# A change to a kernel

A Trainium2 kernel in raw Bass. Each change is traced through the code before it is run; then its result is given, and at the end why.

## The inputs

From the reference program:

~~~python
D_MODEL = 1024
BATCH = 1
SEQ = 512
DEPTH = 1
DEC_BATCH = 8
DEC_SEQ = 8
PAST_LEN = 256
PAGE_SIZE = 128
N_HEADS = 8
N_KV = 2
GROUP = N_HEADS // N_KV
HEAD_DIM = 64
ATTN_W = N_HEADS * HEAD_DIM
KV_W = N_KV * HEAD_DIM
CMP_LEN = 32
CMP_STRIDE = 16
SEL_LEN = 64
N_SEL = 8
WINDOW = 512
Q_BLOCK = 128
FORCE_BONUS = 1000.0
CONV_CH = D_MODEL // 2
CONV_WIDTH = 31
D_FF = 2816
FFN_CONV_WIDTH = 3
IN_W = ATTN_W + 6 * KV_W + 3 * N_HEADS + 2 * CONV_CH + 2 * D_MODEL
EPS = 1e-6
NEG = -1e30
TINY = 1e-30
kernel_name = "nsa_conformer_gated_hybrid_step"
~~~

The reference program's inputs, by name, type and shape:

~~~text
x_prompt: float32 [1, 512, 1024]
x_sample: float32 [8, 8, 1024]
cache_kv: float32 [1, 20, 128, 4, 2, 64]
state_kv_win: float32 [1, 8, 256, 2, 2, 64]
state_conv: float32 [1, 8, 30, 512]
state_ffn: float32 [1, 8, 2, 5632]
page_table: int32 [8, 2]
norm_mix_pre: float32 [1, 1024]
norm_mix_post: float32 [1, 1024]
norm_ffn_pre: float32 [1, 1024]
norm_ffn_post: float32 [1, 1024]
w_in: float32 [1, 1024, 4376]
w_phi_k: float32 [1, 2048, 64]
b_phi_k: float32 [1, 64]
w_phi_v: float32 [1, 2048, 64]
b_phi_v: float32 [1, 64]
w_attn_out: float32 [1, 512, 1024]
conv_w: float32 [1, 31, 512]
conv_b: float32 [1, 512]
conv_ln_g: float32 [1, 512]
conv_ln_b: float32 [1, 512]
w_conv_out: float32 [1, 512, 1024]
w_out: float32 [1, 1024, 1024]
w_up: float32 [1, 1024, 5632]
ffn_conv_w: float32 [1, 3, 5632]
ffn_conv_b: float32 [1, 5632]
w_down: float32 [1, 2816, 1024]
~~~

## The kernel

This version passes the check below. Parts that the changes do not touch are left out, as marked.

~~~python
from contextlib import ExitStack
import concourse.bass as bass
from concourse import mybir
F32 = mybir.dt.float32
F32R = mybir.dt.float32r
BF16 = mybir.dt.bfloat16
I32 = mybir.dt.int32
ALU = mybir.AluOpType
ACT = mybir.ActivationFunctionType
AX = mybir.AxisListType
P = 128
D = 1024
KT = D // P
SEQ = 512
DB, DT = 8, 8
NS = DB * DT
NT = SEQ + NS
TT = 5
HALF = NT // 2
PAST = 256
PAGE = 128
NPG = DB * PAST // PAGE
HEADS, KVH, G, HD = 8, 2, 4, 64
CL, CS = 32, 16
NCP = (SEQ - CL) // CS + 1
NCS = (PAST + DT - CL) // CS + 1
CC_T = SEQ + DB * PAST
NCALL = (CC_T - CL) // CS + 1
CH = 512
CT = CH // P
# ... lines 31 to 34 left out
FF = 2816
FT = FF // P
FW = 3
UEXT = 2 + SEQ + DB * (2 + DT)
CEXT = UEXT - 2
# ... lines 40 to 58 left out
S_KV = S_GLU + 2 * CT
S_Q = S_KV + 6
# ... lines 61 to 63 left out
S_MRG = S_G0 + KT
S_OUT = S_MRG + KT
S_UP = S_OUT + KT
S_DOWN = S_UP + 2 * FT
S_END = S_DOWN + FT
KV_SLOT = (2, 3, 0, 4, 1, 5)
S_CMP_K = S_KV + 1
# ... lines 71 to 77 left out
AHEAD = 1
# ... lines 79 to 86 left out
UNITS = [(4 + hf, 0, g, c) for hf in range(2) for c in (0, 1, 2) for g in range(KVH)]
# ... lines 88 to 90 left out
LAST = [max(n for n, u in enumerate(UNITS) if u[0] == q) for q in range(6)]
# ... lines 92 to 94 left out
ORDER = (0, 4, 1, 2, 3)
# ... lines 96 to 111 left out
    assert done == [CW] * 3
    return plan
# ... lines 114 to 126 stand in the diff
def build_layer(nc, x_prompt, x_sample, cache_kv, state_kv_win, state_conv, state_ffn, page_table,
                g_mix_pre, g_mix_post, g_ffn_pre, g_ffn_post, w_in, w_phi_k, b_phi_k, w_phi_v, b_phi_v,
# ... lines 129 to 133 left out
    with ctx:
        base = (nc.sbuf_base + 63) // 32 * 32
        def at(name, shape, dt, col):
            return nc.alloc_sbuf_tensor_at(name, shape, dt, offset=base + 4 * col)
        A = 0
        B = A + 2 * KT * NT
        C = B + 6 * 1024
# ... lines 141 to 144 left out
        H = GK + 2 * DB * PAST
        I = H + NPG * P
        J = I + 4096 + 2 * CC_T + 2 * 768
        K = J + CT * EXT + CT * NT + 8
# ... lines 149 to 155 left out
        qT = at("qT", [P, G, NT], F32, C)
# ... lines 157 to 160 left out
        sg = at("sg", [P, NT], F32, E + 384 + 1024)
        gT = at("gT", [24, NT], F32, DD + 2 * NT)
# ... lines 163 to 169 stand in the diff
        g1 = at("g1", [P, KT, NT], F32, I)
        oh = at("oh", [P, G, NT], F32R, C)
        ol = at("ol", [P, G, NT], F32R, DD + 2 * NT)
# ... lines 173 to 205 left out
        x1 = at("x1", [P, TT, D], F32, K - TT * D)
# ... lines 207 to 211 left out
        ulast = at("ulast", [P, 2 * FT, 18], F32, U2 + 2 * CEXT + NT)
        assert U2 + 2 * CEXT + NT + 2 * FT * 18 <= K - TT * D
        fb = at("fb", [P, TT, D], F32, A)
        ustage = at("ustage", [18, 2 * FF], F32, A + 2 * KT * NT - 2 * FF)
        junk2 = at("junk2", [P, 4, D], F32, A + TT * D)
        gpost2 = at("gpost2", [P, D], F32, C + 2 * FT * NT)
        junk3 = at("junk3", [P, D], F32, C + 2 * FT * NT + D)
        used = [K]
        def small(name, shape, dt=F32):
            cols = 1
            for d in shape[1:]:
                cols *= d
            if dt == BF16:
                cols = (cols + 1) // 2
            t = at(name, shape, dt, used[0])
            used[0] += (cols + 7) // 8 * 8
            return t
        ident = small("ident", [P, P])
# ... lines 230 to 234 left out
        rselT = small("rselT", [G, P])
        rsel = small("rsel", [P, G])
        cneg = small("cneg", [P, 4, NCP])
        c01 = small("c01", [P, 4, NCP])
# ... lines 239 to 244 stand in the diff
        nmax = small("nmax", [P, NU])
        esum = small("esum", [P, NU])
        rinv = small("rinv", [P, NU])
# ... lines 248 to 254 stand in the diff
        qs = small("qs", [P, 2, P])
        cmax = small("cmax", [P, HEADS])
        csum = small("csum", [P, HEADS])
# ... lines 258 to 263 left out
        ps = ctx.enter_context(nc.psum_tensor("ps", [P, 8, 512], F32))
# ... lines 265 to 268 left out
        def sem(name):
            return ctx.enter_context(nc.semaphore(name))
        raw_in = [sem("raw_in0"), sem("raw_in1")]
        hi_done = sem("hi_done")
# ... lines 273 to 275 left out
        scv_in = sem("scv_in")
        x_in = [sem(f"x_in{i}") for i in range(TT)]
# ... lines 278 to 284 stand in the diff
        par_ok = sem("par_ok")
        scv_t = sem("scv_t")
# ... lines 287 to 295 left out
        past_ev = sem("past_ev")
# ... lines 297 to 305 left out
        cc_ok = sem("cc_ok")
# ... lines 307 to 315 left out
        cst_t = sem("cst_t")
        cst_ok = sem("cst_ok")
# ... lines 318 to 323 stand in the diff
        vc_ok = sem("vc_ok")
        rsel_ok = sem("rsel_ok")
# ... lines 326 to 334 left out
        pt_part = sem("pt_part")
        pt_ok = sem("pt_ok")
# ... lines 337 to 343 stand in the diff
        ce_ok = sem("ce_ok")
        pc_ok = sem("pc_ok")
        pct_full = sem("pct_full")
        pct_ok = sem("pct_ok")
        oh_ok = sem("oh_ok")
# ... lines 349 to 386 left out
        u_ev = [sem("u_ev0"), sem("u_ev1")]
# ... lines 388 to 394 left out
        h_ok = sem("h_ok")
        ul_t = sem("ul_t")
        ul_ev = sem("ul_ev")
        ffn_out = sem("ffn_out")
        d_ev = sem("d_ev")
        gp2_in = sem("gp2_in")
        d_tile = sem("d_tile")
        d_sq = sem("d_sq")
# ... lines 403 to 405 left out
        rs4_pre = sem("rs4_pre")
        rs4_step = sem("rs4_step")
        rs4 = sem("rs4")
        y_ok = sem("y_ok")
        y_out = sem("y_out")
# ... lines 411 to 428 left out
        whc = wh[:, :, :].rearrange("p s (k n) -> p s k n", n=512)
        wlc = wl[:, :, :].rearrange("p s (k n) -> p s k n", n=512)
# ... lines 431 to 459 left out
        def _(sp):
# ... lines 461 to 476 left out
            for r in range(G):
                s = S_Q + r
                ring_free(s)
                for g in range(KVH):
                    c0 = (g * G + r) * HD
# ... lines 482 to 501 left out
            with sp.Fori(0, FT) as i:
                for j in range(2):
# ... lines 504 to 506 left out
                    sp.wait_ge(lo_done, split)
                    sp.dma_start(rawk[:, b], w_up_v[:, :, bass.ds(c1 - P, P)]).then_inc(raw_in[b], 16)
            for half in range(2):
                for kc in range(FT // 2):
                    s = S_DOWN + half * (FT // 2) + kc
# ... lines 512 to 522 stand in the diff
            pool.dma_start(ptab[:, :], page_table.rearrange("b j -> (b j)").unsqueeze(0)).then_inc(ptab_in, 16)
            init = [0]
            def fill(t, v):
                pool.wait_ge(pool_init, init[0])
                nc.gpsimd.memset(t, v).then_inc(pool_init, 1)
                init[0] += 1
# ... lines 529 to 555 left out
            for g in range(KVH):
                rows = slice(g * HD, (g + 1) * HD)
# ... lines 558 to 560 left out
            for g in range(KVH):
                rows = slice(g * HD, (g + 1) * HD)
                select(cmpmask[rows, :], ALU.is_ge, NEG, 0, [[-DT, DB], [0, NCS]], 1)
                select(cmpmask[rows, :], ALU.is_ge, NEG, DT - 1, [[DT, DB], [0, NCS]], -1)
            fill(rselT[:, :], 1.0)
            select(rselT[:, :], ALU.is_equal, 0.0, 0, [[0, 4], [-1, G], [0, DT]], 1)
            fill(cneg[:, :, :], 0.0)
# ... lines 568 to 581 stand in the diff
            for n in range(NPG):
# ... lines 583 to 587 left out
            pool.dma_start(wins_v[:, 0:PAST, :], state_kv_win[0].rearrange("b t a g h -> b t (a g h)"))\
                .then_inc(win_out, 16)
            for j in range(2):
# ... lines 591 to 598 stand in the diff
                    pool.wait_ge(conv_3, l - 1)
                nc.gpsimd.tensor_tensor(yc[:, CT - 1, :], yc[:, CT - 1, :], cprod[:, l % 3, :], ALU.add)\
                    .then_inc(conv_3, 1)
            pool.wait_ge(gsel_ok, 1)
            for n, (q, r, g, c) in enumerate(UNITS):
# ... lines 604 to 607 left out
                nc.gpsimd.tensor_scalar(w, w, rinv[:, n:n + 1], gate, ALU.mult, ALU.mult).then_inc(scaled, 1)
                if n in LN_ADD:
# ... lines 610 to 619 left out
                    src = yc if j < 3 else lnsq
# ... lines 621 to 624 left out
            for i in range(TT):
                src = x_prompt[0, i * P:(i + 1) * P, :] if i < 4 else xs_v
                pool.dma_start(x1[0:ROWS[i], i, :], src).then_inc(x1_in, 16)
            pool.dma_start(gffn[:, :], g_ffn_pre[0].partition_broadcast(P)).then_inc(gf_in, 16)
            for m in range(KT):
                pool.wait_ge(m_mul, 2 * m + 2)
                if m >= 2:
                    pool.wait_ge(m_ok, 2 * (m - 1) + AHEAD)
# ... lines 633 to 638 stand in the diff
            with pool.Fori(0, FT) as i:
                pool.wait_ge(h_ok, 2 * i + AHEAD)
                pool.wait_ge(cv_step, 6 * i + 6 + AHEAD)
# ... lines 642 to 659 left out
        def _(act):
# ... lines 661 to 667 left out
            for vec, col in ((ffn_conv_b, P_FB), (conv_b, P_CB), (g_mix_pre, P_GPRE), (g_ffn_pre, P_GFFN),
                             (conv_ln_g, P_LNG), (conv_ln_b, P_LNB)):
                rows = vec[0].rearrange("(t p) -> t p", p=P)
# ... lines 671 to 694 left out
            for k in range(KT):
                act.wait_ge(z_full, k + 1)
# ... lines 697 to 711 stand in the diff
                nc.scalar.copy(cst[96:96 + HIST, 2, :], ps[0:HIST, 5, :]).then_inc(cst_ok, 1)
                for q, (_, nb) in enumerate(SEQ_GROUPS):
                    act.wait_ge(cst_t, q + 2)
                    nc.scalar.copy(cst[0:nb * SB_S, q, :], ps[0:nb * SB_S, (6, 7, 4)[q], :]).then_inc(cst_ok, 1)
                act.wait_ge(cst_ok, 4)
# ... lines 717 to 728 left out
            def conv_products(l0, l1):
                for l in range(l0, l1):
# ... lines 731 to 736 left out
                    for part in range(2):
                        w, src, dst = tap(CT - 1, l, part)
# ... lines 739 to 750 left out
            def past(n):
                act.wait_ge(past_t, n + 1)
                bk = 4 + n % 4
# ... lines 754 to 760 left out
            for s in range(S_G0):
# ... lines 762 to 770 left out
                elif s < S_Q:
                    nc.scalar.copy(kvT[:, KV_SLOT[s - S_KV], :], pair(e % 2)).then_inc(kv_ok, 1)
                elif s < S_GATE:
                    nc.scalar.mul(qT[:, s - S_Q, :], pair(e % 2), HD ** -0.5).then_inc(q_ok, 1)
                elif s == S_GATE:
# ... lines 776 to 781 stand in the diff
                    past(2 * s)
                    past(2 * s + 1)
                if s == S_CMP_K + 1:
# ... lines 785 to 811 left out
            def gate_out(j):
# ... lines 813 to 820 left out
                    act.wait_ge(s_full, 6)
# ... lines 822 to 827 stand in the diff
                if n < NU:
# ... lines 829 to 831 left out
                    nc.scalar.activation(probs_at[n % 4][:, 0:width(n)], ps[:, n % 3, 0:width(n)], ACT.Exp,
                                         bias=nmax[:, n:n + 1], accum_out=esum[:, n:n + 1]).then_inc(exp_ok, 1)
                m = n - 4
                if 0 <= m < NU and m % 2:
                    q, _, _, c = UNITS[m]
                    act.wait_ge(pt_full, m + 1)
                    if m >= 4:
                        act.wait_ge(pv_done, m - 3)
                    if q < 4:
                        nc.scalar.copy(pT_at[m % 4][:, 0:width(m)], ps[:, 4 + m % 2, 0:width(m)]).then_inc(pt_odd, 1)
                    elif c == 0:
                        nc.scalar.copy(pT_at[m % 4][0:DB * NCS, 0:P], ps[0:DB * NCS, 4 + m % 2, 0:P])\
                            .then_inc(pt_odd, 1)
                    else:
# ... lines 846 to 851 stand in the diff
                    if n == 2 * p + 1:
# ... lines 853 to 855 left out
                if n == 5:
                    act.wait_ge(ktok_ok, TT)
                    act.dma_start(kvs_v, ktok[0:NS, TT - 1, 0:512]).then_inc(kv_out, 16)
# ... lines 859 to 865 left out
                for h in range(2):
                    c = n - LN_SQ[h]
                    if 0 <= c < CT:
                        act.wait_ge(ln_xc, CT * h + c + 1)
                        cols = slice(h * HALF, (h + 1) * HALF)
                        nc.scalar.activation(lnsq[:, c, cols], yc[:, c, cols], ACT.Square).then_inc(ln_sq, 1)
# ... lines 872 to 874 left out
                if n == LN_SWISH:
                    for c in range(CT):
                        act.wait_ge(ln_xn, c + 1)
# ... lines 878 to 894 stand in the diff
                nc.scalar.activation(ms[:, m % 2, 0, :], g0_at[m], ACT.Sigmoid).then_inc(m_sig, 1)
            act.wait_ge(kv_out, 16 * (4 * 2 + 1 + DB))
# ... lines 897 to 902 left out
            for st in range(2, 8):
# ... lines 904 to 906 left out
                nc.scalar.copy(out_w(st)[0], raw[:, s % 2, :]).then_inc(hi_done, 1)
            def square(i, half, s_end, junk_i, done):
                if i == TT - 1:
                    act.wait_ge(low_sum, half + 1)
                elif half == 1:
                    act.wait_ge(d_tile, i + 1)
# ... lines 913 to 919 stand in the diff
                nc.scalar.copy(hb[0:NS, 3, :], pf[NS:P, 1024 * OUT_AT[4]:1024 * OUT_AT[4] + D]).then_inc(o_low, 1)
            def square_out(i):
# ... lines 922 to 926 left out
                nc.scalar.activation(hb[0:m, i, :], out_ps(i), ACT.Square, accum_out=ss[0:m, i:i + 1]).then_inc(o_sq, 1)
# ... lines 928 to 940 left out
            def z2_high(n):
                i, src, high, _ = z2_piece(n)
# ... lines 943 to 976 left out
            with act.Fori(0, FT) as i:
                for j in range(2):
# ... lines 979 to 981 left out
                    nc.scalar.copy(wh[:, b, :], raw[:, b, :]).then_inc(hi_done, 1)
                    act.wait_ge(cv_step, 6 * i + AHEAD)
                    nc.scalar.copy(u[:, j, 2:2 + SEQ], pair(j, 0, SEQ)).then_inc(u_ev[j], 1)
                    nc.scalar.copy(u[:, j, 2 + SEQ:UEXT].rearrange("p (b t) -> p b t", t=DT + 2)[:, :, 2:DT + 2],
                                   pair(j, SEQ, NT).rearrange("p (b t) -> p b t", t=DT)).then_inc(u_ev[j], 1)
                act.wait_ge(cv_step, 6 * i + 3 + AHEAD)
                nc.scalar.activation(cv[:, 0, :], cv[:, 0, :], ACT.Gelu_apprx_tanh).then_inc(act_ok, 1)
            for kc in range(FT // 2):
# ... lines 990 to 996 stand in the diff
                act.wait_ge(rs4_step, 2 * ORDER.index(i) + 2)
                m = ROWS[i]
                nc.scalar.activation(rstd[0:m, i:i + 1], ss[0:m, i:i + 1], ACT.Sqrt).then_inc(rs4, 1)
            for half in range(2):
                order = ORDER if half else range(TT)
                if half == 0:
# ... lines 1003 to 1017 stand in the diff
        @block.vector
        def _(dve):
            def lo(s):
                dve.wait_ge(hi_done, s + 1)
# ... lines 1022 to 1024 left out
            for counted in (m_ok, cv_step, h_ok):
                dve.sem_inc(counted, AHEAD)
# ... lines 1027 to 1241 left out
            for st in range(2, 8):
                s = S_OUT + st
                dve.wait_ge(hi_done, s + 1)
                high, low = out_w(st)
                nc.vector.tensor_tensor(low, raw[:, s % 2, :], high.bitcast(F32), ALU.subtract).then_inc(lo_done, 1)
            def gained(i, half, sq, out, gain, done):
# ... lines 1248 to 1254 stand in the diff
                nc.vector.tensor_scalar(ssh[:, 0, 0:4], ssh[:, 0, 0:4], 1.0 / D, EPS, ALU.mult, ALU.add)\
                    .then_inc(pre, 1)
                nc.vector.tensor_scalar(ssh[0:NS, 0, 4:5], ssh[0:NS, 0, 4:5], 1.0 / D, EPS, ALU.mult, ALU.add)\
                    .then_inc(pre, 1)
            def mean_square(i, sq, pre, step):
                m = ROWS[i]
                t = ORDER.index(i)
                dve.wait_ge(sq, TT + t + 1)
                dve.wait_ge(pre, 2)
                nc.vector.scalar_tensor_tensor(ss[0:m, i:i + 1], ssh[0:m, 1, i:i + 1], 1.0 / D, ssh[0:m, 0, i:i + 1],
# ... lines 1265 to 1277 stand in the diff
                nc.vector.tensor_scalar(ss[0:m, i:i + 1], ss[0:m, i:i + 1], 1.0 / D, EPS, ALU.mult, ALU.add)\
                    .then_inc(rs2_step, 1)
                dve.wait_ge(rs2_step, 2 * nth_out(i) - 1)
                nc.vector.reciprocal(ss[0:m, i:i + 1], ss[0:m, i:i + 1]).then_inc(rs2_step, 1)
                nc.vector.tensor_tensor(hb[0:m, i, :], out_ps(i), gpost[0:m, :], ALU.mult).then_inc(o_ev, 1)
# ... lines 1283 to 1300 left out
            def z2_low(n):
                _, src, high, low = z2_piece(n)
# ... lines 1303 to 1345 left out
            with dve.Fori(0, FT) as i:
# ... lines 1347 to 1377 left out
                nc.vector.tensor_tensor(hp[:, bass.ds(i, 1), SEQ + P:2 * NT], hs[:, 0:SEQ].unsqueeze(1),
                                        hp[:, bass.ds(i, 1), 0:SEQ].bitcast(F32), ALU.subtract).then_inc(h_ok, 1)
                nc.vector.tensor_tensor(hp[:, bass.ds(i, 1), NT:SEQ + P], hs[:, SEQ:NT].unsqueeze(1),
                                        hp[:, bass.ds(i, 1), SEQ:NT].bitcast(F32), ALU.subtract).then_inc(h_ok, 1)
            for kc in range(FT // 2):
                lo(S_DOWN + kc + 2)
# ... lines 1384 to 1390 stand in the diff
            join(0)
            for i in range(TT):
                gained(i, 0, d_sq, fb, gpost2, d_ev)
            first_half(d_sq, rs4_pre)
# ... lines 1395 to 1406 stand in the diff
                (ah, al), (bh, bl) = a, b
                nc.tensor.matmul(out, ah, bh, start=start, stop=False)
                nc.tensor.matmul(out, ah, bl, start=False, stop=False)
                return nc.tensor.matmul(out, al, bh, start=False, stop=stop)
            def tile(q, slot, k0, kn, src, m=P, view=None, halves=(0, 1)):
                for h in halves:
                    cols = slice(h * HALF, (h + 1) * HALF)
# ... lines 1414 to 1430 left out
            def turn_x(src, full, taken):
                for k in range(KT):
# ... lines 1433 to 1436 left out
                    for i in range(TT):
                        c0 = 1024 * (k % 4) + i * P
# ... lines 1439 to 1450 left out
            def past(n):
# ... lines 1452 to 1455 left out
                if n >= 4:
                    pe.wait_ge(past_ev, 3 * (n - 3))
                for j, c0 in enumerate((0, 128, 256, 512)):
# ... lines 1459 to 1484 stand in the diff
                                                 ext[:, c, c0:c0 + nb * SB_S], ident[:, :])
                    mm.then_inc(cst_t, 1)
            def kv_rows(i):
                if i == 0:
                    pe.wait_ge(kv_ok, 6)
                    pe.wait_ge(cst_ok, 4)
# ... lines 1491 to 1497 stand in the diff
                mm.then_inc(ktok_t, 1)
# ... lines 1499 to 1519 stand in the diff
                pe.wait_ge(lo_done, s + 1)
# ... lines 1521 to 1541 left out
                if s < S_KV:
                    past(2 * s)
# ... lines 1544 to 1555 stand in the diff
                    pe.wait_ge(gt_ok, 1)
# ... lines 1557 to 1561 left out
                if s == S_GSEL:
                    pe.wait_ge(const_ok, 2)
                    pe.wait_ge(gtok_ok, 2)
                    nc.tensor.transpose(ps[:, 5, 256:256 + G], rselT[:, :], ident[0:G, 0:G])
                    for hf in range(2):
                        mm = nc.tensor.matmul(ps[:, 5, 128 + 32 * hf:128 + 32 * hf + 24], rowsel[0:NS, hf, :],
# ... lines 1568 to 1574 stand in the diff
                for x in range(x0, x1):
                    t, h, k = x // 16, x // 8 % 2, x % 8
                    s = S_G0 + t
                    cols = slice(h * HALF, (h + 1) * HALF)
# ... lines 1579 to 1594 left out
            def scores(p):
# ... lines 1596 to 1600 left out
                if q < 4:
# ... lines 1602 to 1608 left out
                    for rows, bk in heads:
                        nc.tensor.matmul(ps[:, bk, w - P:w], identb[:, :], causal[:, :], start=False, stop=True)\
                            .then_inc(s_full, 1)
                    return
# ... lines 1613 to 1619 stand in the diff
                    return
                for b in range(4):
                    k0 = (4 * hf + b) * PAST
# ... lines 1623 to 1631 left out
            def turn(p):
# ... lines 1633 to 1636 left out
                for n in (2 * p, 2 * p + 1):
                    w = width(n)
                    c0 = 0
# ... lines 1640 to 1645 left out
            def values(p):
# ... lines 1647 to 1653 left out
                if q < 4:
                    cols = slice(r * P, (r + 1) * P)
# ... lines 1656 to 1688 left out
            for n in range(NU + 6):
# ... lines 1690 to 1710 left out
                for h in range(2):
                    cols = slice(h * HALF, (h + 1) * HALF)
# ... lines 1713 to 1749 left out
            conv_out(1)
# ... lines 1751 to 1769 stand in the diff
                for half in range(2):
                    for kc in range(kn // 2 - 2 * half):
                        s = s0 + half * (kn // 2) + kc
# ... lines 1773 to 1783 stand in the diff
                pe.wait_ge(lo_done, s0 + kn - 1)
                pe.wait_ge(lhs_ok, 2 * kn + AHEAD)
                tile_mm(1, kn // 2 - 2, 0)
                tile_mm(1, kn // 2 - 2, 4)
                pe.wait_ge(lo_done, s0 + kn)
                tile_mm(1, kn // 2 - 1, 4).then_inc(low_in, 1)
                tile_mm(1, kn // 2 - 1, 0).then_inc(tile_done, 1)
                for i in range(1, TT - 1):
                    tile_mm(1, kn // 2 - 2, i)
                    tile_mm(1, kn // 2 - 1, i).then_inc(tile_done, 1)
            pe.wait_ge(m_mul, 2 * KT - 2)
            def out_mm(i, kc, half):
                w = [v.rearrange("p (k n) -> p k n", n=512) for v in out_w(2 * kc + half)]
                cols = slice(half * 512, (half + 1) * 512)
                for kk in range(2):
                    k = 2 * kc + kk
                    if i == 4:
                        planes = mst[k // 4][:, k % 4, :]
# ... lines 1802 to 1861 left out
            with pe.Fori(1, FT) as i:
                for j in range(2):
                    pe.wait_ge(lo_done, 2 * i + (S_UP + j + 1))
                    pe.wait_ge(u_ev[j], 2 * i + AHEAD)
                    tile(j, (S_UP + j) % 2, 0, KT, z2).then_inc(slot_used, 1)
            def last_rows(half, kc):
# ... lines 1868 to 1883 stand in the diff
        "w_out", "w_up", "ffn_conv_w", "ffn_conv_b", "w_down"]
_OUTS = [(1, SEQ, D), (DB, DT, D), (1, 1, SEQ, 4, KVH, HD), (1, DB, DT, 4, KVH, HD), (1, 1, SEQ, 2, KVH, HD),
         (1, DB, PAST + DT, 2, KVH, HD), (1, 1, HIST, CH), (1, DB, HIST, CH), (1, 1, FW - 1, 2 * FF),
# ... lines 1887 to 1903 left out
~~~

## The check

Each version is built for the chip and then run in the instruction-level simulator with its race detector on. The run must end, and the outputs must be finite and agree with the reference within bounds. A version can fail by a data race, a semaphore race, a deadlock, NaN or inf, wrong values, a read of memory that it has not written, or a refusal by the build. The simulator fills memory that was never written with NaN and refuses most reads of bytes that still belong to an earlier tile.

## Change 1, to the kernel above

~~~diff
--- before.py
+++ after.py
@@ -114,13 +114,15 @@
 TAPS = tap_plan()
 def place(q):
     return 5 - q if q < 4 else q - 4
-FILL = [(2, 2)] * 6 + [(1, 1)] * 16 + [(2, 1), (2, 1), (2, 0)] * 2 + [(2, 2)] * 10 + [(4, 4), (2, 2), (2, 2)]
+FILL = [(2, 2)] * 6 + [(1, 1)] * 16 + [(2, 1), (2, 1), (2, 0)] * 2 + [(2, 2)] * 10 + [(4, 4), (2, 2), (0, 4)]
 def fill_at(p, place):
     x = sum(a + b for a, b in FILL[:p])
     return (x, x + FILL[p][0]) if place == 0 else (x + FILL[p][0], x + sum(FILL[p]))
 FILL_END = [min(p for p in range(len(FILL)) if fill_at(p, 1)[1] >= 8 * (j + 1)) for j in range(2 * KT)]
 assert sum(a + b for a, b in FILL) == 16 * KT and len(FILL) == NPAIR + 3
 assert all(fill_at(p, 1)[1] == 8 * (j + 1) for j, p in enumerate(FILL_END))
+DBANK = ((0, 1, 4, 5, 6), (2, 3, 7, 0, 1))
+LBANK = (2, 3, 7)
 def width(n):
     q, _, _, c = UNITS[n]
     return (q + 1) * P if q < 4 else (DB * NCS if c == 0 else PAST + NS)
@@ -163,7 +165,8 @@
         vwin = at("vwin", [P, NPG, P], F32, FV)
         kpast = at("kpast", [P, 2, DB * PAST], F32, GK)
         vsel = at("vsel", [P, NPG, P], F32, H)
-        phi = at("phi", [P, CL, P], F32, I)
+        phi = at("phi", [P, 2, CS, P], F32, I)
+        yj = at("yj", [P, KVH, CC_T // CS], F32, C + 4 * NT - KVH * CC_T // CS)
         cc = at("cc", [P, 2, CS, CC_T // CS], F32, I + 4096)
         page = at("page", [P, 2, 768], F32, I + 4096 + 2 * CC_T)
         cst = at("cst", [P, 3, CH], F32, I + 4096 + 2 * CC_T)
@@ -239,6 +242,7 @@
         mean_w = small("mean_w", [P, P])
         par = small("par", [P, P_ALL])
         bphi = small("bphi", [P, 2])
+        warm = at("warm", [P, 1], F32, used[0] - 1)
         ss = small("ss", [P, TT])
         ssh = small("ssh", [P, 2, TT])
         rstd = small("rstd", [P, TT])
@@ -248,7 +252,7 @@
         gtok = small("gtok", [P, TT, 24])
         gsel4 = small("gsel4", [P, 2, 6, G])
         gsel = small("gsel", [P, 2, 6])
-        kcmp = small("kcmp", [P, NCP + DB * NCS])
+        kcmp = small("kcmp", [P, KVH * NCP + DB * NCS])
         vcmpT = small("vcmpT", [P, NCP + DB * NCS])
         vcp = small("vcp", [NCP, P])
         vcs = small("vcs", [DB * NCS, P])
@@ -278,7 +282,7 @@
         ptab_in = sem("ptab_in")
         bphi_in = sem("bphi_in")
         page_in = [sem("page_in0"), sem("page_in1")]
-        phi_in = sem("phi_in")
+        phi_in = [sem("phi_in0"), sem("phi_in1")]
         pool_init = sem("pool_init")
         const_ok = sem("const_ok")
         par_t = sem("par_t")
@@ -318,6 +322,8 @@
         cst_out = sem("cst_out")
         kv_out = sem("kv_out")
         win_out = sem("win_out")
+        cmp_y = sem("cmp_y")
+        cmp_yo = sem("cmp_yo")
         cmp_mm = sem("cmp_mm")
         cmp_ok = sem("cmp_ok")
         vc_t = sem("vc_t")
@@ -337,7 +343,6 @@
         pt_odd = sem("pt_odd")
         pt_half = sem("pt_half")
         pv_done = sem("pv_done")
-        cs_half = sem("cs_half")
         cs_full = sem("cs_full")
         cs_step = sem("cs_step")
         ce_in = sem("ce_in")
@@ -512,11 +517,16 @@
                     ring_free(s)
                     sp.dma_start(rawc[:, s % 2], w_down_v[:, 2 * kc:2 * kc + 2, half * 512:(half + 1) * 512])\
                       .then_inc(raw_in[s % 2], 16)
-            for t, i in enumerate(ORDER):
+            for t, i in enumerate(ORDER[:-1]):
                 sp.wait_ge(y_ok, t + 1)
                 dst = y_prompt[0, i * P:(i + 1) * P, :] if i < 4 else ys_v
                 sp.dma_start(dst, x1[0:ROWS[i], i, :]).then_inc(y_out, 16)
-            sp.wait_ge(y_out, 16 * TT)
+            i = ORDER[-1]
+            for h in range(2):
+                sp.wait_ge(y_ok, TT + h)
+                cols = slice(h * 512, (h + 1) * 512)
+                sp.dma_start(y_prompt[0, i * P:(i + 1) * P, cols], x1[:, i, cols]).then_inc(y_out, 16)
+            sp.wait_ge(y_out, 16 * (TT + 1))
         @block.gpsimd
         def _(pool):
             pool.sem_inc(h_mul, AHEAD)
@@ -568,14 +578,16 @@
             select(cneg[:, :, :], ALU.is_ge, NEG, 1 - CL, [[P, 4], [-CS, NCP]], 1)
             fill(c01[:, :, :], 1.0)
             select(c01[:, :, :], ALU.is_ge, 0.0, 1 - CL, [[P, 4], [-CS, NCP]], 1)
-            fill(phi[:, :, :], 0.0)
+            fill(kcmp[:, 0:KVH * NCP], 0.0)
             pool.wait_ge(pool_init, init[0])
             nc.gpsimd.memset(mean_w[:, :], 1.0 / CH).then_inc(const_ok, 1)
-            def load_phi(w):
+            def load_phi(w, j):
+                v = w[0].rearrange("(f l h) e -> f h l e", h=HD, l=CS)
                 for g in range(KVH):
-                    pool.dma_start(phi[g * HD:(g + 1) * HD, :, g * HD:(g + 1) * HD],
-                                   w[0].rearrange("(l h) e -> h l e", h=HD)).then_inc(phi_in, 16)
-            load_phi(w_phi_k)
+                    for f in range(2):
+                        pool.dma_start(phi[g * HD:(g + 1) * HD, j, :, f * HD:(f + 1) * HD], v[f])\
+                            .then_inc(phi_in[j], 16)
+            load_phi(w_phi_k, 0)
             for g in range(KVH):
                 for q, b in enumerate((b_phi_k, b_phi_v)):
                     pool.dma_start(bphi[g * HD:(g + 1) * HD, q:q + 1], b[0].unsqueeze(1)).then_inc(bphi_in, 16)
@@ -591,8 +603,7 @@
                 pool.wait_ge(kv_ok, j + 1)
                 nc.gpsimd.tensor_copy(cc[:, j, :, 0:SEQ // CS],
                                       kvT[:, KV_SLOT[j], 0:SEQ].rearrange("p (a s) -> p s a", s=CS)).then_inc(cc_ok, 1)
-            pool.wait_ge(cmp_mm, 1)
-            load_phi(w_phi_v)
+            load_phi(w_phi_v, 1)
             for l in range(1, CW):
                 pool.wait_ge(conv_prod, 2 * (l + 1))
                 if l > 1:
@@ -633,6 +644,7 @@
                 nc.gpsimd.tensor_tensor(msum[:, m % 2, :], ms[:, m % 2, 0, :], ms[:, m % 2, 1, :], ALU.add)\
                     .then_inc(m_sum, 1)
             pool.wait_ge(slot_used, S_OUT)
+            pool.wait_ge(hi_done, S_OUT + 6)
             pool.dma_start(gpost[:, :], g_mix_post[0].partition_broadcast(P)).then_inc(gp_in, 16)
             pool.wait_ge(kv_out, 16 * (4 * 2 + 1 + DB))
             pool.dma_start(sf[:, :], state_ffn[0].rearrange("b t f -> (b t) f")).then_inc(sf_in, 16)
@@ -697,15 +709,27 @@
                 nc.scalar.activation(zh[:, k, :], pf[:, 1024 * (k % 4):1024 * (k % 4) + NT], ACT.Copy,
                                      scale=par[:, P_GPRE + k:P_GPRE + k + 1]).then_inc(zhi_ok, 1)
             def cmp_bias(j):
-                dst = (kcmp, vcmpT)[j]
                 act.wait_ge(cmp_mm, j + 1)
-                bk = 4
-                nc.scalar.activation(dst[:, 0:NCP], ps[:, bk, 0:NCP], ACT.Identity, bias=bphi[:, j:j + 1])\
-                    .then_inc(cmp_ok, 1)
+                bk, c0 = 4, 256
+                if j == 0:
+                    act.wait_ge(const_ok, 2)
+                    for g in range(KVH):
+                        rows = slice(g * HD, (g + 1) * HD)
+                        nc.scalar.activation(kcmp[rows, g * NCP:(g + 1) * NCP], ps[rows, bk, c0:c0 + NCP],
+                                             ACT.Identity, bias=bphi[rows, j:j + 1]).then_inc(cmp_ok, 1)
+                    dst = kcmp[:, KVH * NCP:]
+                else:
+                    nc.scalar.activation(vcmpT[:, 0:NCP], ps[:, bk, c0:c0 + NCP], ACT.Identity, bias=bphi[:, j:j + 1])\
+                        .then_inc(cmp_ok, 1)
+                    dst = vcmpT[:, NCP:]
+                c0 += SEQ // CS
                 nc.scalar.activation(
-                    dst[:, NCP:].rearrange("p (b n) -> p b n", n=NCS),
-                    ps[:, bk, SEQ // CS:SEQ // CS + DB * PAST // CS].rearrange("p (b n) -> p b n", b=DB)[:, :, 0:NCS],
+                    dst.rearrange("p (b n) -> p b n", n=NCS),
+                    ps[:, bk, c0:c0 + DB * PAST // CS].rearrange("p (b n) -> p b n", b=DB)[:, :, 0:NCS],
                     ACT.Identity, bias=bphi[:, j:j + 1]).then_inc(cmp_ok, 1)
+            def cmp_halves(j):
+                act.wait_ge(cmp_y, j + 1)
+                nc.scalar.copy(yj[:, :, :], ps[:, 4:6, 0:CC_T // CS]).then_inc(cmp_yo, 1)
             def state_rows_out():
                 act.wait_ge(vcopy, 2 * NPG)
                 act.wait_ge(cst_t, 1)
@@ -776,6 +800,10 @@
                     nc.scalar.activation(gT[:, :], pair(e % 2, m=24), ACT.Sigmoid).then_inc(gt_ok, 1)
                 else:
                     nc.scalar.activation(g1[:, s - S_G1, :], pair(e % 2), ACT.Sigmoid).then_inc(g1_ok, 1)
+                if s == S_CMP_K:
+                    cmp_halves(0)
+                if s == S_Q + 1:
+                    cmp_halves(1)
                 if s == S_Q + 2:
                     cmp_bias(1)
                 if s < S_KV:
@@ -822,6 +850,7 @@
                 else:
                     act.wait_ge(pv_done, LAST[5] + 1)
                 nc.scalar.copy(g0_at[t][:, (j % 2) * HALF:(j % 2 + 1) * HALF], ps[:, 3, 0:HALF]).then_inc(g0_ev, 1)
+            nc.scalar.activation(warm[:, :], ident[:, 0:1], ACT.Exp)
             act.wait_ge(cst_out, 16 * (1 + DB))
             act.wait_ge(conv_3, CW - 1)
             for n in range(NU + 7):
@@ -846,6 +875,17 @@
                         nc.scalar.copy(pT_at[m % 4][:, 0:PAST], ps[:, 4 + m % 2, 0:PAST]).then_inc(pt_half, 1)
                         nc.scalar.copy(pT_at[m % 4][0:NS, PAST:PAST + P], ps[0:NS, 4 + m % 2, PAST:PAST + P])\
                             .then_inc(pt_odd, 1)
+                for q in (3, 2, 1, 0, 4, 5):
+                    if n == LAST[q] + 6:
+                        act.wait_ge(pv_done, LAST[q] + 1)
+                        if q < 4:
+                            nc.scalar.copy(oh[:, :, q * P:(q + 1) * P],
+                                           ps[:, 6, :].rearrange("p (r t) -> p r t", r=G)).then_inc(oh_ok, 1)
+                        else:
+                            t0 = SEQ + (q - 4) * (NS // 2)
+                            nc.scalar.copy(oh[:, :, t0:t0 + NS // 2].rearrange("p r (b t) -> p b r t", t=DT),
+                                           ps[:, 6, 0:P].rearrange("p (b r t) -> p b r t", r=G, t=DT))\
+                                .then_inc(oh_ok, 1)
                 if n == 2:
                     hi(S_G0 + 1)
                 for j, p in enumerate(FILL_END):
@@ -878,17 +918,6 @@
                         nc.scalar.activation(lnsq[:, c, :], yc[:, c, :], ACT.Silu,
                                              bias=par[:, P_LNB + c:P_LNB + c + 1],
                                              scale=par[:, P_LNG + c:P_LNG + c + 1]).then_inc(silu_ok, 1)
-                for q in (3, 2, 1, 0, 4, 5):
-                    if n == LAST[q] + 6:
-                        act.wait_ge(pv_done, LAST[q] + 1)
-                        if q < 4:
-                            nc.scalar.copy(oh[:, :, q * P:(q + 1) * P],
-                                           ps[:, 6, :].rearrange("p (r t) -> p r t", r=G)).then_inc(oh_ok, 1)
-                        else:
-                            t0 = SEQ + (q - 4) * (NS // 2)
-                            nc.scalar.copy(oh[:, :, t0:t0 + NS // 2].rearrange("p r (b t) -> p b r t", t=DT),
-                                           ps[:, 6, 0:P].rearrange("p (b r t) -> p b r t", r=G, t=DT))\
-                                .then_inc(oh_ok, 1)
             def gate_0(m):
                 if m >= 2:
                     act.wait_ge(m_sum, m - 1)
@@ -913,7 +942,7 @@
                 else:
                     act.wait_ge(slot_used, s_end)
                 m = ROWS[i]
-                nc.scalar.activation(junk_i[0:m], ps[0:m, (half * TT + i) % 8, :], ACT.Square,
+                nc.scalar.activation(junk_i[0:m], ps[0:m, DBANK[half][i], :], ACT.Square,
                                      accum_out=ssh[0:m, half, i:i + 1]).then_inc(done, 1)
             def low_out():
                 act.wait_ge(o_tile, nth_out(4))
@@ -990,7 +1019,7 @@
                 hi(S_DOWN + kc + 2)
                 for q in range(2 * kc, min(2 * kc + 2, 11)):
                     act.wait_ge(ul_t, q + 1)
-                    nc.scalar.copy(ustage[:, q * 512:(q + 1) * 512], ps[0:18, 5 + q % 3, :]).then_inc(ul_ev, 1)
+                    nc.scalar.copy(ustage[:, q * 512:(q + 1) * 512], ps[0:18, LBANK[q % 3], :]).then_inc(ul_ev, 1)
             act.wait_ge(ffn_out, 32)
             act.wait_ge(gp2_in, 16)
             def root4(i):
@@ -1003,15 +1032,13 @@
                     act.wait_ge(slot_used, S_DOWN + FT // 2)
                 else:
                     act.wait_ge(low_in, 1)
-                nc.scalar.copy(fb[0:NS, TT - 1, half * 512:(half + 1) * 512], ps[NS:P, (half * TT + TT - 1) % 8, :])\
+                nc.scalar.copy(fb[0:NS, TT - 1, half * 512:(half + 1) * 512], ps[NS:P, DBANK[half][TT - 1], :])\
                     .then_inc(low_up, 1)
                 for t, i in enumerate(order):
                     jk = junk2[:, i, half * 512:(half + 1) * 512] if i < 4 else junk3[:, half * 512:(half + 1) * 512]
                     square(i, half, S_DOWN + (half + 1) * (FT // 2), jk, d_sq)
-                    if half == 1 and t > 0:
-                        root4(order[t - 1])
-                if half == 1:
-                    root4(order[TT - 1])
+                    if half == 1:
+                        root4(i)
                 if half == 0:
                     for kc in range(FT // 2, FT - 2):
                         hi(S_DOWN + kc + 2)
@@ -1248,7 +1275,7 @@
                 dve.wait_ge(sq, half * TT + (ORDER.index(i) if half else i) + 1)
                 m = ROWS[i]
                 cols = slice(half * 512, (half + 1) * 512)
-                nc.vector.tensor_tensor(out[0:m, i, cols], ps[0:m, (half * TT + i) % 8, :], gain[0:m, cols],
+                nc.vector.tensor_tensor(out[0:m, i, cols], ps[0:m, DBANK[half][i], :], gain[0:m, cols],
                                         ALU.mult).then_inc(done, 1)
             def first_half(sq, pre):
                 dve.wait_ge(sq, TT)
@@ -1265,13 +1292,13 @@
                                                ALU.mult, ALU.add).then_inc(step, 1)
                 dve.wait_ge(step, 2 * t + 1)
                 nc.vector.reciprocal(ss[0:m, i:i + 1], ss[0:m, i:i + 1]).then_inc(step, 1)
-            def add_normed(i, src, rs, ev, ok):
+            def add_normed(i, src, rs, ev, ok, cols):
                 m = ROWS[i]
                 t = ORDER.index(i)
                 dve.wait_ge(rs, t + 1)
                 dve.wait_ge(ev, TT + t + 1)
-                nc.vector.scalar_tensor_tensor(x1[0:m, i, :], src[0:m, i, :], rstd[0:m, i:i + 1], x1[0:m, i, :],
-                                               ALU.mult, ALU.add).then_inc(ok, 1)
+                nc.vector.scalar_tensor_tensor(x1[0:m, i, cols], src[0:m, i, cols], rstd[0:m, i:i + 1],
+                                               x1[0:m, i, cols], ALU.mult, ALU.add).then_inc(ok, 1)
             def scaled_out(i):
                 dve.wait_ge(o_sq, nth_out(i))
                 m = ROWS[i]
@@ -1384,7 +1411,7 @@
             dve.wait_ge(gp2_in, 16)
             dve.wait_ge(ffn_out, 32)
             def join(half):
-                bank = (half * TT + TT - 1) % 8
+                bank = DBANK[half][TT - 1]
                 dve.wait_ge(low_up, half + 1)
                 nc.vector.tensor_tensor(ps[0:NS, bank, :], ps[0:NS, bank, :],
                                         fb[0:NS, TT - 1, half * 512:(half + 1) * 512], ALU.add).then_inc(low_sum, 1)
@@ -1395,12 +1422,14 @@
             for kc in range(FT // 2, FT - 2):
                 lo(S_DOWN + kc + 2)
             join(1)
-            for t in range(TT + 1):
-                if t < TT:
-                    gained(ORDER[t], 1, d_sq, fb, gpost2, d_ev)
-                    mean_square(ORDER[t], d_sq, rs4_pre, rs4_step)
-                if t >= 1:
-                    add_normed(ORDER[t - 1], fb, rs4, d_ev, y_ok)
+            for i in ORDER:
+                mean_square(i, d_sq, rs4_pre, rs4_step)
+                gained(i, 1, d_sq, fb, gpost2, d_ev)
+                if i != ORDER[-1]:
+                    add_normed(i, fb, rs4, d_ev, y_ok, slice(0, D))
+                else:
+                    add_normed(i, fb, rs4, d_ev, y_ok, slice(0, 512))
+                    add_normed(i, fb, rs4, d_ev, y_ok, slice(512, D))
         @block.tensor
         def _(pe):
             def three(out, a, b, start, stop):
@@ -1459,26 +1488,33 @@
                     mm = nc.tensor.transpose(ps[:, 4 + n % 4, j * P:(j + 1) * P], page[:, n % 2, c0:c0 + P],
                                              ident[:, :])
                 mm.then_inc(past_t, 1)
-            def compress(j, t0=0, t1=CL):
-                if t0 == 0:
-                    pe.wait_ge(phi_in, 32 * (j + 1))
-                    pe.wait_ge(cc_ok, j + 1)
-                    pe.wait_ge(past_ev, 3 * NPG)
-                    if j == 1:
-                        pe.wait_ge(cst_ok, 4)
-                for t in range(t0, t1):
-                    mm = nc.tensor.matmul(ps[:, 4, 0:NCALL], phi[:, t, :],
-                                          cc[:, j, t % CS, t // CS:t // CS + NCALL],
-                                          start=(t == 0), stop=(t == CL - 1))
-                if t1 == CL:
-                    mm.then_inc(cmp_mm, 1)
+            def compress(j):
+                pe.wait_ge(phi_in[j], 64)
+                pe.wait_ge(cc_ok, j + 1)
+                pe.wait_ge(past_ev, 3 * NPG)
+                if j == 1:
+                    pe.wait_ge(cst_ok, 4)
+                for t in range(CS):
+                    for g in range(KVH):
+                        rows = slice(g * HD, (g + 1) * HD)
+                        mm = nc.tensor.matmul(ps[:, 4 + g, 0:CC_T // CS], phi[rows, j, t, :], cc[rows, j, t, :],
+                                              start=(t == 0), stop=(t == CS - 1))
+                mm.then_inc(cmp_y, 1)
+            def join_halves(j):
+                pe.wait_ge(cmp_yo, j + 1)
+                for f in range(2):
+                    for g in range(KVH):
+                        mm = nc.tensor.matmul(ps[g * HD:(g + 1) * HD, 4, 256:256 + NCALL],
+                                              ident[:, f * HD:(f + 1) * HD], yj[:, g, f:f + NCALL],
+                                              start=(f == 0), stop=(f == 1))
+                mm.then_inc(cmp_mm, 1)
             def state_rows():
                 for c in range(CT):
                     mm = nc.tensor.transpose(ps[0:HIST, 5, c * P:(c + 1) * P], ext[:, c, SEQ:SEQ + HIST], ident[:, :])
                 mm.then_inc(cst_t, 1)
                 for q, (b0, nb) in enumerate(SEQ_GROUPS):
                     if q == 2:
-                        pe.wait_ge(cmp_ok, 2)
+                        pe.wait_ge(cmp_ok, 3)
                     for c in range(CT):
                         c0 = HIST + SEQ + b0 * SB_S
                         mm = nc.tensor.transpose(ps[0:nb * SB_S, (6, 7, 4)[q], c * P:(c + 1) * P],
@@ -1491,7 +1527,7 @@
                 elif i < 4:
                     pe.wait_ge(ktok_ok, i)
                 else:
-                    pe.wait_ge(cmp_ok, 4)
+                    pe.wait_ge(cmp_ok, 5)
                 for j in range(6):
                     c0 = (6 if i < 4 else 4) * 512 + j * P
                     mm = nc.tensor.transpose(pf[0:ROWS[i], c0:c0 + P], kvT[:, KV_SLOT[j], i * P:i * P + ROWS[i]], ident[:, :])
@@ -1499,21 +1535,18 @@
             def cmp_scores(i):
                 q0 = (3 - i) * P
                 if i == 0:
-                    pe.wait_ge(cmp_ok, 4)
+                    pe.wait_ge(cmp_ok, 5)
                 else:
                     pe.wait_ge(pct_ok, 2 * i)
                 if i in (1, 2):
                     pe.wait_ge(ln_xc, CT * i)
                 if i == 3:
                     pe.wait_ge(ln_step, 2)
-                for h in range(HEADS):
-                    g, r = h // G, h % G
-                    if h == G:
-                        pe.wait_ge(cs_half, i + 1)
-                    mm = nc.tensor.matmul(ps[:, 7, h * 32:h * 32 + NCP], qT[g * HD:(g + 1) * HD, r, q0:q0 + P],
-                                          kcmp[g * HD:(g + 1) * HD, 0:NCP], start=True, stop=True)
-                    if h == G - 1:
-                        mm.then_inc(cs_half, 1)
+                out = ps[:, 7, 0:HEADS * 32].rearrange("p (g r n) -> p g r n", g=KVH, n=32)
+                for r in range(G):
+                    mm = nc.tensor.matmul(out[:, :, r, 0:NCP], qT[:, r, q0:q0 + P],
+                                          kcmp[:, 0:KVH * NCP].rearrange("p (g n) -> p g n", g=KVH),
+                                          start=True, stop=True)
                 mm.then_inc(cs_full, 1)
             z = (zh, zl)
             for s in range(S_G0):
@@ -1544,12 +1577,16 @@
                     past(2 * s + 1)
                 if s == S_CMP_K:
                     compress(0)
+                if s == S_CMP_K + 1:
+                    join_halves(0)
                 if s == S_CST:
                     state_rows()
                 if s >= S_TOK and s < S_GATE:
                     kv_rows(s - S_TOK)
                 if s == S_Q + 1:
                     compress(1)
+                if s == S_Q + 2:
+                    join_halves(1)
                 if s == S_GATE - 1:
                     kv_rows(TT - 1)
                 if s == S_GTOK:
@@ -1568,7 +1605,7 @@
                                               gtok[0:NS, 4, :], start=True, stop=True)
                     mm.then_inc(gsel_mm, 1)
                 if s == S_VC:
-                    pe.wait_ge(cmp_ok, 4)
+                    pe.wait_ge(cmp_ok, 5)
                     nc.tensor.transpose(ps[0:NCP, 6, 256:256 + P], vcmpT[:, 0:NCP], ident[:, :])
                     nc.tensor.transpose(ps[0:DB * NCS, 6, 384:384 + P], vcmpT[:, NCP:], ident[:, :]).then_inc(vc_t, 1)
             def gate(x0, x1):
@@ -1613,7 +1650,7 @@
                 hf = q - 4
                 if c == 0:
                     for rows, bk in heads:
-                        nc.tensor.matmul(ps[:, bk, 0:w], qs[rows, hf, :], kcmp[rows, NCP:], start=True, stop=False)
+                        nc.tensor.matmul(ps[:, bk, 0:w], qs[rows, hf, :], kcmp[rows, KVH * NCP:], start=True, stop=False)
                     for rows, bk in heads:
                         nc.tensor.matmul(ps[:, bk, 0:w], rowsel[rows, hf, :], cmpmask[rows, :], start=False,
                                          stop=True).then_inc(s_full, 1)
@@ -1751,19 +1788,19 @@
             for m in range(2, KT):
                 attn_out(m)
                 conv_out(m)
-            def token_major(s0, kn, lhs_ok, bank4, taken, tile_done, after):
+            def token_major(s0, kn, lhs_ok, taken, tile_done, after):
                 def tile_mm(half, kc, i):
                     s = s0 + half * (kn // 2) + kc
                     for kk in range(2):
                         k = 2 * kc + kk
                         if i == TT - 1:
                             planes = hp[:, k, SEQ:SEQ + P]
-                            nc.tensor.matmul(ps[:, (half * TT + i) % 8, :], planes, whc[:, s % 2, kk, :],
+                            nc.tensor.matmul(ps[:, DBANK[half][i], :], planes, whc[:, s % 2, kk, :],
                                              start=k == 0, stop=False)
-                            mm = nc.tensor.matmul(ps[:, (half * TT + i) % 8, :], planes, wlc[:, s % 2, kk, :],
+                            mm = nc.tensor.matmul(ps[:, DBANK[half][i], :], planes, wlc[:, s % 2, kk, :],
                                                   start=False, stop=k == kn - 1)
                             continue
-                        mm = three(ps[:, (half * TT + i) % 8, :],
+                        mm = three(ps[:, DBANK[half][i], :],
                                    (hp[:, k, i * P:(i + 1) * P], hp[:, k, SEQ + P + i * P:SEQ + P + (i + 1) * P]),
                                    (whc[:, s % 2, kk, :], wlc[:, s % 2, kk, :]), k == 0, k == kn - 1)
                     return mm
@@ -1773,11 +1810,10 @@
                         pe.wait_ge(lo_done, s + 1)
                         pe.wait_ge(lhs_ok, 4 * kc + 4 + AHEAD)
                         for i in range(TT):
-                            bk = half * TT + i
-                            if half == 0 and kc == 0 and bk == 4:
-                                pe.wait_ge(bank4[0], bank4[1])
-                            if kc == 0 and bk >= 8:
-                                pe.wait_ge(taken, bk - 8 + 1)
+                            if half and kc == 0 and i == 0:
+                                pe.wait_ge(ul_ev, 11)
+                            if half and kc == 0 and i >= 3:
+                                pe.wait_ge(taken, i - 2)
                             mm = tile_mm(half, kc, i)
                         mm.then_inc(slot_used, 1)
                         after(half, kc)
@@ -1868,16 +1904,16 @@
                 if half or kc > 5:
                     return
                 pe.wait_ge(u_kept, 4 * FT)
+                pe.wait_ge(u_ev[1], 2 * FT + AHEAD)
                 for q in range(2 * kc, min(2 * kc + 2, 11)):
                     if q >= 3:
                         pe.wait_ge(ul_ev, q - 2)
                     for t in range(4):
-                        mm = nc.tensor.transpose(ps[0:18, 5 + q % 3, t * P:(t + 1) * P], ulast[:, 4 * q + t, :],
+                        mm = nc.tensor.transpose(ps[0:18, LBANK[q % 3], t * P:(t + 1) * P], ulast[:, 4 * q + t, :],
                                                  ident[:, :])
                     mm.then_inc(ul_t, 1)
             pe.wait_ge(u_ev[0], 2 * FT + AHEAD)
-            pe.wait_ge(u_ev[1], 2 * FT + AHEAD)
-            token_major(S_DOWN, FT, h_ok, (u_ev[1], 2 * FT + AHEAD), d_ev, d_tile, last_rows)
+            token_major(S_DOWN, FT, h_ok, d_ev, d_tile, last_rows)
 _INS = ["x_prompt", "x_sample", "cache_kv", "state_kv_win", "state_conv", "state_ffn", "page_table",
         "norm_mix_pre", "norm_mix_post", "norm_ffn_pre", "norm_ffn_post", "w_in", "w_phi_k", "b_phi_k",
         "w_phi_v", "b_phi_v", "w_attn_out", "conv_w", "conv_b", "conv_ln_g", "conv_ln_b", "w_conv_out",
~~~

### Trace

1. Inventory, in diff order.
- `FILL`: last entry (2,2) becomes (0,4). New `DBANK`, `LBANK`.
- `phi` becomes [P,2,CS,P]; `yj` is laid over the tail of `qT`; `warm` uses one pad column after `bphi`; `kcmp` grows by 31 columns.
- `phi_in` is split in two; `cmp_y` and `cmp_yo` are new; `cs_half` is gone.
- SP: the last output tile leaves in two halves.
- Pool: fills `kcmp` instead of `phi`; `load_phi` is re-laid; its `cmp_mm` wait is dropped; a `hi_done` wait precedes the gpost load.
- ACT: `cmp_bias`, `cmp_halves`, warm Exp, `oh` copies moved up, bank names, root order.
- DVE: bank names, `add_normed` columns, tail order.
- PE: `compress`, `join_halves`, `cmp_ok` counts, `cmp_scores`, token_major banks and waits.

2. FILL. The sum is 24+32+16+40+8+4+4=128=16*8, and the length is 6+16+6+10+3=41. Entry totals are unchanged, so FILL_END is unchanged. `gate(x,x)` is an empty loop. Every chunk still ends at the end of a pair, so a gate in pair p needs only evacuations from earlier pairs.

3. phi layout. 2·16·128=4096 columns, the same as 32·128, so `cc` at I+4096 is untouched. `"(f l h) e -> f h l e"` with l=16, h=64 gives f=2; each `v[f]` is [64,16,64] and the target is [64,16,64]. Per j there are 2·2 DMAs of 16, so 64, which `pe.wait_ge(phi_in[j], 64)` matches. Are all bytes read written? Rows g, slot j, all t, and both 64-column halves are covered, so the dropped zero fill is not missed. Dropping `cmp_mm` is safe since slot 1 is separate from slot 0.

4. compress. CC_T/CS=2560/16=160. Matmul: K=64 rows of g, M=128 (f,e), N=160, into bank 4+g. The two row tiles go to different banks, so the row-tile collision the Trainium skill warns of (PSUM) does not arise. For j=0, banks 4 to 7 were used by `past`; `past_ev` 3*NPG covers that. For j=1, bank 4 (state_rows q=2) and bank 5 (history) were evacuated by `cst_ok` 4; `kv_rows(i<4)` uses pf 3072.., that is banks 6 and 7.

5. cmp_halves and join. ACT copies `ps[:, 4:6, 0:160]` after `cmp_y`, then increments `cmp_yo`. PE waits on it, then writes bank 4 columns 256..414 (NCALL=159). For g=0 quadrants 0 and 1 are written, for g=1 quadrants 2 and 3, so the second start does not clear the first group's bits; f=1 accumulates. Value: ident columns f*64.. select row f*64+e of `yj[:,g,n+f]`, giving y0[n]+y1[n+1]. Window n covers blocks n and n+1, so this is right.

6. Does `yj` collide with `qT`? yj starts at C+2304-320, which is qT[:,3,256:576], written at s=S_Q+3. The last yj read is `join_halves(1)` at S_Q+2, and ACT's `cmp_bias(1)` at S_Q+2 waits `cmp_mm` 2 before ACT reaches S_Q+3. The second yj write (S_Q+1) follows `cmp_y` 2, which PE raises after its first join. Earlier tenants of that part of C stand in lines left out.

7. Can this stretch deadlock? PE at S_CMP_K+1 waits `cmp_yo` 1; ACT raises it in iteration S_CMP_K, after that tile's evacuation, which needs only PE's tile S_CMP_K. The same holds for S_Q+1 and S_Q+2. `state_rows` follows `join_halves(0)` in the text, so bank 5 is already copied provided S_CST is at least S_CMP_K+1. S_CST itself is left out, but `state_rows` already waited for the bias of j=0, which ACT can reach only after PE issues tile S_CMP_K+1; that places S_CST there or later.

8. cmp_ok counts. j=0: two row blocks plus one is 3; j=1: two more is 5. Waits 3 (state_rows bank 4) and 5 (kv_rows(4), cmp_scores, S_VC) match. Sample columns: 256+32+7·16+14=414, the last one written. `kcmp` is filled by Pool before mean_w's `const_ok` increment, and ACT waits `const_ok` 2 before overwriting the diagonal blocks. So off-diagonal zeros are written and ordered.

9. cmp_scores. K=128 with block-diagonal [P,2,31]; out `[:, :, r, 0:31]` lands at (4g+r)·32, the old h·32. Zero times the other group's finite q adds nothing. One full-height row tile replaces two, so `cs_half` is no longer needed. Each r is a single start/stop group, so clearing bits loses no data. Sample scores read `kcmp[rows, 62:]`, 120 wide, where cmp_bias writes.

10. `warm`: bphi takes 2 of 8 padded columns and warm sits in the eighth. Nothing reads it; `ident` was ordered by the earlier `const_ok` 2 wait.

11. Moved `oh` copies. At n=LAST[q]+6 ACT now waits `pv_done` before this iteration's gate_out. Could PE's values need that gate_out? By step 2 a gate in pair p needs only earlier pairs. Whether PE's layer-norm matmuls of the same n come before values is in lines left out. Bank 6 is freed sooner, which hurts nothing.

12. Pool's `hi_done` S_OUT+6 is raised in ACT's st loop. The printed part of that loop writes `out_w`, and Pool's later loads are not what it copies. The wait closes.

13. Down-projection banks. Half 0: 0,1,4,5,6; half 1: 2,3,7,0,1; last rows: 2,3,7. Up tiles: pair 0 is taken as banks 0 and 1, pair 1 as 2 and 3, in line with `past` owning 4 to 7. PE now waits only `u_ev[0]` at entry, which frees 0 and 1; 4 to 6 are idle. Before bank 2, `last_rows` waits `u_ev[1]` 2·FT+AHEAD. q=3 reuses bank 2 after `ul_ev` 1. Half 1, i=0 waits `ul_ev` 11, covering 2, 3 and 7; i=3 (bank 0) waits `d_ev` 1; i=4 (bank 1) waits `d_ev` 2. `gained(0,0)` and `gained(1,0)` read exactly banks 0 and 1 after ACT's square (`d_sq`). ACT's 11 copies come before its half-0 squares, with `ul_t` raised in kc 0 to 5, so no cycle.

14. Tail. PE order is tile 4 (`low_in`), 0, 1, 2, 3. ACT copies bank 1 rows 64..127; DVE join adds into bank 1 after `low_up`; square(4) waits `low_sum` 2. Then per tile: ACT square raises `d_sq` 5+t+1, DVE mean_square raises `rs4_step` to 2t+2, ACT root4 raises `rs4` t+1, DVE gained then add_normed. At t=0: d_sq 6, step 2, rs4 1, d_ev 6. At t=4: d_sq 10, step 10, rs4 5, d_ev 10. ACT's next square needs only PE, or join, which is already done. No cycle.

15. Output. `y_ok` goes 1..4, then 5 and 6 for tile 3's halves; SP waits 5 and 6. `y_out` is 16·6, matching TT+1. ORDER[-1]=3 is a 128-row prompt tile, so `x1[:, i, cols]` is fully written. Other callers of `add_normed` would need an `ev` count above TT, which `o_ev` (one per tile) does not give, so none is expected unseen.

16. Weighing. No printed line leads to a failure. The riskiest access is `yj` over live qT space together with bank 5 in compress; `cmp_bias(1)`'s `cmp_mm` wait and `cmp_yo` close it. Remaining doubt is unseen tenants of C, the PE order around values, and 128 bytes of growth. The forecast is a pass.

Verdict before the run: it passes the check (chance of passing: 86 in 100).

### Result

The version was refused by the build.

~~~text
AssertionError: SBUF tensor warm_138 offset=221148 not aligned to 32
  line 1937, in kernel: build_layer(nc, *args)
  line 245, in build_layer: warm = at("warm", [P, 1], F32, used[0] - 1)
  line 139, in at: return nc.alloc_sbuf_tensor_at(name, shape, dt, offset=base + 4 * col)
~~~

## Trying a fix

The message refuses `warm` because its SBUF offset, 221148, is not a multiple of 32. `at` turns a column into `base + 4 * col`, and `base` is a multiple of 32. `bphi = small("bphi", [P, 2])` reserves eight columns from 221120, so `used[0]` then stands at 221152. The added `at("warm", [P, 1], F32, used[0] - 1)` steps back four bytes to 221148, which is 28 past a 32-byte boundary. A repair can supply one scratch column for the early Exp without a tensor of its own there. `small("warm", ...)` would also align, but adds 32 bytes to a total that is partly left out. A third column of `bphi` lies inside its reserved eight and moves nothing. The other new placement, `yj`, lies 1984 columns past C, or 7936 bytes, a multiple of 32.

~~~diff
--- before.py
+++ after.py
@@ -242,6 +242,5 @@
         mean_w = small("mean_w", [P, P])
         par = small("par", [P, P_ALL])
-        bphi = small("bphi", [P, 2])
-        warm = at("warm", [P, 1], F32, used[0] - 1)
+        bphi = small("bphi", [P, 3])
         ss = small("ss", [P, TT])
         ssh = small("ssh", [P, 2, TT])
@@ -851,5 +850,5 @@
                     act.wait_ge(pv_done, LAST[5] + 1)
                 nc.scalar.copy(g0_at[t][:, (j % 2) * HALF:(j % 2 + 1) * HALF], ps[:, 3, 0:HALF]).then_inc(g0_ev, 1)
-            nc.scalar.activation(warm[:, :], ident[:, 0:1], ACT.Exp)
+            nc.scalar.activation(bphi[:, 2:3], ident[:, 0:1], ACT.Exp)
             act.wait_ge(cst_out, 16 * (1 + DB))
             act.wait_ge(conv_3, CW - 1)
~~~

`bphi` still starts at 221120 and `ss` at 221152, so no offset moves and no misaligned tensor remains in print. The Exp writes column 2, while the bias loads and `cmp_bias` use columns 0 and 1, so no byte is shared. The new risk is an unseen use of all of `bphi`, which is unlikely. Larger doubts are faults the refusal hid: the 128 bytes added by `kcmp`, earlier tenants under `yj`, and the order around the moved `oh` copies. A pass is expected. Chance of passing: 82 in 100.

The patched version passed the check.

The pass confirms that the misaligned placement was the fault and that the other hunks hold together in this check; none was tested alone, and the patched version was not run on a chip. The patch cures the fault and gives up nothing: the early Exp stays, and its scratch column adds no bytes. `small("warm", [P, 1])` would also have aligned it, at 32 bytes more on a total that is partly left out. Calling a whole-tensor use of `bphi` unlikely was a guess at left-out lines.

## Why change 1 failed

A tensor placed at a fixed SBUF offset as `at` places it here must start on a multiple of 32 bytes, however small it is. The rule is stated by the message, and the kernel's own rounding follows it. Before the change `small` protected these lines: it advances `used[0]` by `(cols + 7) // 8 * 8`, so each of its tensors starts on the grid. A slice such as `bphi[:, 2:3]` is not an allocation and needs no such start.

On a chip. The build refuses this version, so no program exists and nothing reaches a chip.

The trace in hindsight. Step 10 went wrong: "bphi takes 2 of 8 padded columns and warm sits in the eighth." The place is right, but the step asked only whether the value was read and whether `ident` was ordered. It took for granted that a tensor may be allocated at any column. The printed code spoke against that: `base` is rounded to 32 bytes, `small` rounds every size to 8 columns, and `used[0] - 1` steps one column back from that grid. Step 1 saw that `warm` used a pad column, and no step returned to that as an allocation. Step 16 named `yj` as the riskiest access and counted "128 bytes of growth" without testing any address for alignment. Its "No printed line leads to a failure" is false, since the printed `warm` line does, and so is its forecast of a pass. The patched version keeps `yj` and the other changes that steps 2 to 9 and 11 to 15 took up, and it passes.

To carry over. When a change places a new tensor at a hand-computed SBUF column through a fixed-offset allocator, reduce its byte offset modulo the 32 bytes to which the surrounding code rounds, as well as checking that the bytes are free.
